# A change to a kernel

A Trainium2 kernel in raw Bass. Each change is traced through the code before it is run; then its result is given, and at the end why.

## The inputs

From the reference program:

~~~python
D_MODEL = 2048
BATCH = 1
SEQ = 256
DEPTH = 1
GRID_W = 64
CTX_LEN = 256
EPS = 1e-6
F32 = jnp.float32
SSD_D_INNER = 2048
SSD_HEADDIM = 64
SSD_HEADS = SSD_D_INNER // SSD_HEADDIM
SSD_GROUPS = 4
SSD_STATE = 128
SSD_CHUNK = 128
SSD_CONV = 5
SSD_GN = SSD_GROUPS * SSD_STATE
SSD_XBC = SSD_D_INNER + 2 * SSD_GN
HY_WIDTH = 2048
HY_ORDER = 2
HY_SHORT = 3
HY_EMB = 33
HY_BANDS = (HY_EMB - 1) // 2
HY_FILTER_HIDDEN = 64
HY_DECAY_TARGET = 1e-2
HY_FAST_DECAY_PCT = 0.3
HY_SLOW_DECAY_PCT = 1.5
N_BRANCH = 2
COL_Z = 0
COL_XBC = COL_Z + SSD_D_INNER
COL_DT = COL_XBC + SSD_XBC
COL_HY = COL_DT + 2 * SSD_HEADS
COL_GATE = COL_HY + (HY_ORDER + 1) * HY_WIDTH
IN_COLS = COL_GATE + N_BRANCH * D_MODEL
MOE_GROUPS = 4
MOE_PER_GROUP = 4
MOE_EXPERTS = MOE_GROUPS * MOE_PER_GROUP
MOE_HIDDEN = 512
MOE_TOPK = 2
kernel_name = 'hybrid_ssd_hyena_hmoe_dit_block'
~~~

The reference program's inputs, by name, type and shape:

~~~text
x: float32 [1, 256, 2048]
c: float32 [1, 2048]
ctx: float32 [1, 256, 2048]
c_ctx: float32 [2048]
ada_w: float32 [1, 2048, 12288]
ada_b: float32 [1, 12288]
norm1_g: float32 [1, 2048]
w_in: float32 [1, 2048, 15424]
ssd_conv_w: float32 [1, 5, 3072]
ssd_conv_b: float32 [1, 3072]
ssd_dt_bias: float32 [1, 2, 32]
ssd_a_log: float32 [1, 2, 32]
ssd_d: float32 [1, 32]
ssd_norm_g: float32 [1, 2048]
w_ssd_out: float32 [1, 2048, 2048]
hy_conv_w: float32 [1, 3, 6144]
hy_conv_b: float32 [1, 6144]
hy_f_w1: float32 [1, 33, 64]
hy_f_b1: float32 [1, 64]
hy_f_freq1: float32 [1, 64]
hy_f_w2: float32 [1, 64, 64]
hy_f_b2: float32 [1, 64]
hy_f_freq2: float32 [1, 64]
hy_f_w3: float32 [1, 64, 8192]
hy_bias: float32 [1, 2, 2048]
w_hy_out: float32 [1, 2048, 2048]
gate_b: float32 [1, 4096]
w_o: float32 [1, 2048, 2048]
norm2_g: float32 [1, 2048]
moe_w_rg: float32 [1, 2048, 4]
moe_b_rg: float32 [1, 4]
moe_w_re: float32 [1, 2048, 16]
moe_b_re: float32 [1, 16]
moe_w_gate: float32 [1, 16, 2048, 512]
moe_w_up: float32 [1, 16, 2048, 512]
moe_w_down: float32 [1, 16, 512, 2048]
final_g: float32 [2048]
~~~

## The kernel

This version passes the check below. Parts that the changes do not touch are left out, as marked.

~~~python
import math
from contextlib import ExitStack
import numpy as np
import concourse.bass as bass
from concourse import mybir
F32 = mybir.dt.float32
F32R = mybir.dt.float32r
ACT = mybir.ActivationFunctionType
ALU = mybir.AluOpType
AX_X = mybir.AxisListType.X
ds = bass.ds
P = 128
D = 2048
L = 256
KT = D // P
# ... lines 16 to 19 left out
HEADS, HDIM, GROUPS, STATE, CONV = 32, 64, 4, 128, 5
GH = HEADS // GROUPS
GC = GH * HDIM
XBC = D + 2 * GROUPS * STATE
XB = D + GROUPS * STATE
COL_XBC = D
COL_DT = COL_XBC + XBC
COL_HY = COL_DT + 2 * HEADS
HY_SHORT = 3
COL_GATE = COL_HY + 3 * D
FILT, EMB = 64, 33
# ... lines 31 to 33 left out
RAW, HL = 8, 4
# ... lines 35 to 42 left out
VEC_AT, _n = {}, 0
for _name, _rows in VEC_ROWS:
    VEC_AT[_name] = _n
    _n += _rows
VEC_N = _n
# ... lines 48 to 68 left out
    at = L / 2 - 0.5 - n
# ... lines 70 to 81 left out
class Steps:
    def __init__(self, sem):
        self.sem, self.base, self.i, self.per, self.local = sem, 0, None, 0, 0
# ... lines 85 to 88 left out
    def at(self, back=0):
        n = self.base + self.local - back
        return n if self.i is None else self.i * self.per + n
    def own(self, eng, ins):
        eng.wait_ge(self.sem, self.inc(ins))
    def enter(self, i, per, start=0):
        self.base, self.local, self.i, self.per = self.base + self.local - start * per, 0, i, per
# ... lines 96 to 102 left out
class Stream:
    def __init__(self, k, sem):
        self.k, self.done = k, 0
        self.full = [sem(f"raw_full{s}") for s in range(RAW)]
        self.w_used, self.hi_ready, self.lo_ready = sem("w_used"), sem("hi_ready"), sem("lo_ready")
        self.base = 0
    def slot(self, j, a):
        return self.k.raw[:, j % RAW, :].rearrange("p (a n) -> p a n", a=a)
    def hi(self, j, a):
        return self.k.w_hi[:, j % HL, :].rearrange("p (a n) -> p a n", a=a)
    def lo(self, j, a):
        return self.k.w_lo[:, j % HL, :].rearrange("p (a n) -> p a n", a=a)
    def load(self, sp, j, src):
# ... lines 116 to 122 stand in the diff
                if last and j + RAW >= per and following is None:
                    continue
                sp.wait_ge(used, i * per + (j + 1 + base))
                if j + RAW < per:
                    self.load(sp, j, src(i, j + RAW))
                elif last:
                    self.load(sp, j, following(j + RAW - per))
# ... lines 130 to 136 stand in the diff
        self.wait_full(act, i, per, j)
        act.wait_ge(self.w_used, i * per + (j + 1 + self.base))
        act.activation(self.k.w_hi[:, j % HL, :], self.k.raw[:, j % RAW, :], ACT.Copy).then_inc(self.hi_ready, 1)
    def split_lo(self, dve, i, per, j):
        dve.wait_ge(self.hi_ready, i * per + (j + 1 + self.base))
        dve.tensor_tensor(self.k.w_lo[:, j % HL, :], self.k.raw[:, j % RAW, :],
                          self.k.w_hi[:, j % HL, :].bitcast(F32), ALU.subtract).then_inc(self.lo_ready, 1)
def mm3(pe, out, lhs, rhs, start, stop):
    pe.matmul(out, lhs[0], rhs[0], start=start, stop=False)
    pe.matmul(out, lhs[0], rhs[1], start=False, stop=False)
    return pe.matmul(out, lhs[1], rhs[0], start=False, stop=stop)
def build(nc, io, consts):
    ctx = ExitStack()
    with ctx:
# ... lines 151 to 153 left out
        def place(name, shape, dt=F32, at=None):
            size = -(-4 * int(np.prod(shape[1:])) // 32) * 32
            where = addr[0] if at is None else at
            t = nc.alloc_sbuf_tensor_at(name, list(shape), dt, offset=where)
            assert where + size <= end, (name, where + size - end)
            if at is None:
                addr[0] += size
            k.where[name] = (where, where + size)
            return t
        def after(name):
            return k.where[name][1]
        def sem(name):
            return ctx.enter_context(nc.semaphore(name))
        def sems(phase, *names):
            return [sem(f"{phase}_{n}") for n in names]
        k.where = {}
        k.pool_turn = sem("pool_turn")
        k.own = Steps(sem("dve_own"))
        k.psum = [ctx.enter_context(nc.psum_tensor(f"bank{b}", [P, 512], F32)) for b in range(8)]
        k.raw = place("raw", [P, RAW, SUB])
        k.w_hi = place("w_hi", [P, HL, SUB], F32R)
        k.w_lo = place("w_lo", [P, HL, SUB], F32R)
        h_both = place("h", [P, 2, 2, KT, L], F32R)
        k.h_hi, k.h_lo = h_both[:, 0], h_both[:, 1]
# ... lines 178 to 181 left out
        k.ident, k.upper, k.lower, k.below, k.above, k.ones = (k.tri[:, n, :] for n in range(6))
        k.vcol = place("vcol", [P, VEC_SLOTS * P])
        k.modc = place("modc", [P, 2, KT, 2])
        k.cpad = place("cpad", [P, KT, 32])
        k.small = place("small", [P, 64])
        k.hmid = place("hmid", [P, L])
        free = addr[0]
        st = Stream(k, sem)
# ... lines 190 to 192 left out
        ada_w = wview(io["ada_w"][0])
        w_in = wview(io["w_in"][0])
        def ada_src(i, j):
            return ada_w[:, j // 2:j // 2 + 1, ds(i * D + (j % 2) * SUB, SUB)]
        def ada_strips(pe, bank, j, w):
            kt = j // 2
            for n in range(2):
                strip = 2 * (j % 2) + n
                mm = pe.matmul(bank[32 * strip:32 * strip + 32, :], k.cpad[:, kt, :], w[:, 0, n * 512:(n + 1) * 512],
                               start=(kt == 0), stop=(kt == KT - 1))
            return mm
# ... lines 204 to 209 left out
        def xbc_src(i, j):
            return col_src(w_in, COL_XBC, 512, i, j)
        def z_src(i, j):
            return row_src(w_in, 0, GC, i, j)
# ... lines 214 to 233 stand in the diff
                sp.dma_start(k.tri[:], consts["tri"]).then_inc(s.in_c, 16)
                for name, n in VEC_ROWS:
                    a = io[name][0] if io[name].ndim > 1 else io[name]
                    flat = a if a.ndim == 1 else (
                        a.rearrange("a n -> (a n)"))
                    src = flat[0:n * P].rearrange("(r m) -> r m", m=P)
                    r = 0
                    while r < n:
                        g = VEC_AT[name] + r
                        m = min(n - r, P - g % P)
                        sp.dma_start(rows[g % P:g % P + m, g // P, :], src[r:r + m, :]
# ... lines 245 to 253 stand in the diff
                pool.dma_start(toks[:, 0:TT, :], io["x"][0].rearrange("(t p) d -> p t d", p=P)).then_inc(s.in_tok, 16)
                pool.dma_start(toks[:, TT:2 * TT, :],
                               io["ctx"][0].rearrange("(t p) d -> p t d", p=P)).then_inc(s.in_tok, 16)
                pool.dma_start(feats[:], consts["feats"]).then_inc(s.in_small, 16)
                pool.dma_start(fw1[:], io["hy_f_w1"][0]).then_inc(s.in_small, 16)
                for half in range(2):
                    rows_ = slice(half * FILT, (half + 1) * FILT)
                    pool.dma_start(fw2[rows_, :], io["hy_f_w2"][0]).then_inc(s.in_small, 16)
# ... lines 262 to 322 stand in the diff
                        act.wait_ge(own.sem, own.at())
                    own.inc(act.activation(junk[:], toks[:, t, :], ACT.Square,
# ... lines 325 to 355 stand in the diff
                    own.own(dve, dve.tensor_scalar(farg[:, 1, :], farg[:, 1, :], -ROT, None, ALU.add))
                    own.own(dve, dve.scalar_tensor_tensor(out=farg[:, 0, :], in0=farg[:, 1, :], scalar=-6.28125,
                                                          in1=farg[:, 0, :], op0=ALU.mult, op1=ALU.add))
                    own.own(dve, dve.scalar_tensor_tensor(out=farg[:, 0, :], in0=farg[:, 1, :],
                                                          scalar=-(2 * math.pi - 6.28125),
# ... lines 361 to 366 stand in the diff
                dve.wait_ge(s.norm, 2)
                own.own(dve, dve.reciprocal(k.small[:, 12:16], k.small[:, 8:12]))
                for t in range(4):
                    ins = dve.tensor_scalar(toks[:, t, :], toks[:, t, :], k.small[:, 12 + t:13 + t], None, ALU.mult)
                    own.own(dve, ins)
# ... lines 372 to 418 stand in the diff
        adr = place("p3_ad", [P, 4, 64], at=after("p3_dt"))
        bc = place("p3_bc", [P, 5, HEADS], at=after("p3_ad"))
        assert after("p2_acc") <= k.where["p3_dt"][0]
        halves = place("p2_halves", [P, 64], at=after("p3_bc"))
# ... lines 423 to 460 stand in the diff
                    for t in range(4):
                        mm = pe.matmul(k.psum[7][:, t * 64:(t + 1) * 64], dtx[:, t * P:(t + 1) * P], halves[:],
                                       start=True, stop=True)
                    mm.then_inc(s.dt_tok, 1)
                def decay_sums():
                    pe.wait_ge(s.dts, 1)
# ... lines 467 to 483 left out
                    whole = k.psum[7][:, 256:320].rearrange("p (d h) -> p d h", d=2)
                    for d, (first, second) in enumerate(((3, 2), (2, 3))):
# ... lines 486 to 492 stand in the diff
                        j = 4 * p + q
                        pe.wait_ge(st.lo_ready, i * 8 + j + 1 + st.base)
                        for c in range(2):
                            for kk in range(4):
                                kt = 4 * q + kk
                                w = (st.hi(j, 4)[:, kk, c * P:(c + 1) * P], st.lo(j, 4)[:, kk, c * P:(c + 1) * P])
                                h = ((k.h_hi[:, :, kt, :], k.h_lo[:, :, kt, :]) if both else
# ... lines 500 to 506 stand in the diff
                    pe.wait_ge(s.tok_copied, i * 4 + 2 * p + 2)
                    for c in range(2):
                        for t in range(4):
# ... lines 510 to 525 stand in the diff
            def _(act):
                act.sem_inc(s.padded, 4)
                act.sem_inc(s.silud, 2)
                act.wait_ge(s.zeroed, 1)
                def copy_out(i, p, both):
                    act.wait_ge(st.w_used, i * 8 + 4 * p + 4 + HL + st.base)
                    act.wait_ge(s.conved, i * 4 + 2 * p + 2)
                    for c in range(2):
# ... lines 534 to 539 left out
                        ins.then_inc(s.padded, 1)
                def silu(i, p, both):
                    act.wait_ge(s.conved, i * 4 + 2 * p + 4)
                    if both:
                        act.wait_ge(s.turned, i * 4 + 2 * p + 2)
                    for c in range(2):
                        dst = k.xbc_act[:, 2 * p + c, :] if both else k.ct[:, 2 * p + c, :]
                        x = acc[:, c, 0:XPAD].rearrange("p (r n) -> p r n", r=ROWS)[:, :, 0:GRID_W]
                        ins = act.activation(dst[:, 0:L].rearrange("p (r n) -> p r n", r=ROWS), x, ACT.Silu)
# ... lines 549 to 557 stand in the diff
                    act.wait_ge(s.soft, 1)
                    act.activation(u4[:, 1, :], dtr[:].rearrange("p t n -> p (t n)"), ACT.Abs).then_inc(s.act, 1)
                    act.wait_ge(s.act, 2)
                    act.activation(u4[:, 1, :], u4[:, 1, :], ACT.Exp, scale=-1.0).then_inc(s.act, 1)
                    act.wait_ge(s.soft, 2)
                    act.activation(u4[:, 2, :], u4[:, 3, :], ACT.Ln).then_inc(s.act, 1)
                def decay_exps():
                    act.wait_ge(s.rest, 1)
# ... lines 566 to 595 stand in the diff
                copy_out(5, 1, False)
                silu(5, 1, False)
            @block.vector
            def _(dve):
                own = k.own
                dve.sem_inc(s.conved, 2)
                dve.sem_inc(s.tok_copied, 4)
                def conv(i, p, both):
                    dve.wait_ge(s.padded, i * 4 + 2 * p + 6)
                    dve.wait_ge(s.silud, i * 4 + 2 * p + 2)
# ... lines 606 to 612 left out
                    for tap in range(1, CONV):
                        for c in range(2):
                            dve.wait_ge(own.sem, own.at(1))
# ... lines 616 to 620 left out
                    dve.wait_ge(own.sem, own.at())
                    dve.sem_inc(s.conved, 2)
                def tokens(i, p):
                    for c in range(2):
                        dve.wait_ge(s.turned, i * 4 + 2 * p + c + 5)
# ... lines 626 to 637 stand in the diff
                    dve.wait_ge(s.bc, 48)
                    dt3 = dtr[:]
# ... lines 640 to 643 left out
                    dve.sem_inc(s.soft, 1)
                    dve.wait_ge(s.act, 3)
                    own.own(dve, dve.tensor_scalar(u4[:, 3, :], u4[:, 1, :], 1.0, None, ALU.add))
                    dve.sem_inc(s.soft, 1)
# ... lines 648 to 661 left out
                    dve.sem_inc(s.dts, 1)
                def decay_rest():
                    dve.wait_ge(s.sums, 1)
                    own.own(dve, dve.tensor_copy(u4[:, 0, 0:64], k.psum[7][:, 256:320]))
                    own.own(dve, dve.scalar_tensor_tensor(
                        out=ex[:, 4:6, :], in0=k.psum[6][:, 256:384].rearrange("p (t n) -> p t n", t=2), scalar=-1.0,
                        in1=u4[:, 0, 0:64].unsqueeze(1).to_broadcast([P, 2, 64]), op0=ALU.mult, op1=ALU.add))
# ... lines 669 to 696 stand in the diff
                conv(5, 1, False)
        st.done += 48
        st.base += 48
        ch, cl = k.where["h_hi"][0] + 4 * KT * L, k.where["h_lo"][0] + 4 * KT * L
# ... lines 701 to 725 left out
        ada_b = io["ada_b"][0:1, 2 * D:]
        ada_rows = nc.dram_tensor("ada_rows", (1, 4 * D), F32, kind="Internal").ap()
        k.ada_rows = ada_rows[0]
        with nc.Block() as block:
# ... lines 730 to 750 left out
            def _(pe):
                with pe.Fori(0, GROUPS) as g:
                    def ada(part):
                        if part == 0:
                            pe.wait_ge(s.ada_row, g + 1)
                        for j in range(4 * part, 4 * part + 4):
                            st.wait_full(pe, g, 32, j)
                            ada_strips(pe, k.psum[0], j, st.slot(j, 1)).then_inc(s.ada_used, 1)
# ... lines 759 to 779 left out
                    def between(z):
# ... lines 781 to 811 left out
            def _(act):
                act.sem_inc(s.ada_row, 1)
                with act.Fori(0, GROUPS) as g:
# ... lines 815 to 818 left out
                    def spans_b(z):
                        if z >= 2:
                            act.wait_ge(s.between, g * 4 + z - 1)
                        for h in range(4):
                            col = 4 * (z % 2) + h + HEADS
                            ins = act.activation(spans[z % 2][:, 1, h, :], k.above, ACT.Copy,
                                                 scale=adr[:, z // 2, ds(g * GH + col, 1)])
# ... lines 826 to 936 left out
        (z.gate, z.yz, z.sq, z.ms, z.root, z.scaled, z.turned, z.full, z.hi, z.lo, z.sig, z.kept, z.kept0) = sems(
            "p4", "gate", "yz", "sq", "ms", "root", "scaled", "turned", "full", "hi", "lo", "sig", "kept", "kept0")
        def gate_out_src(half, w_out):
            def src(i, j):
# ... lines 941 to 993 left out
        with nc.Block() as block:
# ... lines 995 to 998 left out
            def _(pool):
                pool.wait_ge(z.lo, GROUPS)
                pool.memset(pad[:], 0.0).then_inc(s.zeroed, 1)
                def load_filter(n):
# ... lines 1003 to 1005 left out
                    cols = slice((n // 2) * 512, (n // 2) * 512 + 512)
# ... lines 1007 to 1047 left out
            def _(pe):
# ... lines 1049 to 1061 left out
                def z_turn(i):
# ... lines 1063 to 1065 left out
                    for c in range(4):
                        for t in range(TT):
                            tr = pe.transpose(k.psum[2 + c // 2][:, (c % 2) * L + t * P:(c % 2) * L + (t + 1) * P],
                                              gz[:, t, c * P:(c + 1) * P], k.ident)
                    tr.then_inc(z.turned, 1)
                def quarter(n, q, banks, a):
                    pe.wait_ge(st.lo_ready, n + 1 + st.base)
                    for c in range(2):
                        for kk in range(4):
                            kt = 4 * q + kk
                            cols = slice(c * P, (c + 1) * P)
# ... lines 1077 to 1104 left out
                def project(b):
# ... lines 1106 to 1154 left out
                def turn(n):
                    pe.wait_ge(s.folded, n + 1)
                    if n % 2 == 0 and n:
                        pe.wait_ge(s.full, n // 2)
                    for part in range(2):
                        for c in range(4):
                            tr = pe.transpose(k.psum[4 + part][:, c * P:(c + 1) * P], fold[:, c, part, :], k.ident)
                    tr.then_inc(s.turned, 1)
# ... lines 1163 to 1454 left out
                def lows(i):
                    dve.wait_ge(s.hi, i + 1)
                    own.own(dve, dve.tensor_tensor(k.ys_lo[:, 4 * i:4 * i + 4, :], x2[:],
                                                   k.ys_hi[:, 4 * i:4 * i + 4, :].bitcast(F32), ALU.subtract))
# ... lines 1459 to 1509 left out
        LIGHT = MG - 1
# ... lines 1511 to 1518 left out
        pick = place("pick", [P, TT, LIGHT * P], at=gt1_at)
# ... lines 1520 to 1532 left out
        first = nc.alloc_sbuf_tensor_at("first", [P, MG], mybir.dt.int32, offset=after("halves8"))
# ... lines 1534 to 1543 left out
        most, rest, sel = k.small[:, 52:56], k.small[:, 56:60], k.small[:, 40:52].rearrange("p (q g) -> p q g", q=LIGHT)
# ... lines 1545 to 1548 left out
        (s.gated, s.merged, s.in_b, s.in_c, s.in_g, s.hi9, s.lo9, s.read, s.xd) = sems(
            "p7", "gated", "merged", "in_b", "in_c", "in_g", "hi9", "lo9", "read", "xd")
# ... lines 1551 to 1925 left out
                def silu(e):
                    act.wait_ge(st.w_used, gate_slab(e, 7) + 1 + HL + st.base)
                    if e:
                        act.wait_ge(s.hidt, e)
                    for t in range(tiles_of(e)):
                        ins = act.activation(sg[:, t, :], k.psum[t][:], ACT.Copy if little(e) else ACT.Silu)
                    ins.then_inc(s.silud, 1)
# ... lines 1933 to 2343 left out
def kernel(**inputs):
# ... lines 2345 to 2348 left out
    for name, value in inputs.items():
# ... lines 2350 to 2353 left out
        io[name] = nc.dram_tensor("in_" + name, a.shape, F32, kind="ExternalInput").ap()
# ... lines 2355 to 2357 left out
    io["out"] = nc.dram_tensor("out", (1, L, D), F32, kind="ExternalOutput").ap()
# ... lines 2359 to 2361 left out
~~~

## The check

Each version is built for the chip and then run in the instruction-level simulator with its race detector on. The run must end, and the outputs must be finite and agree with the reference within bounds. A version can fail by a data race, a semaphore race, a deadlock, NaN or inf, wrong values, a read of memory that it has not written, or a refusal by the build. The simulator fills memory that was never written with NaN and refuses most reads of bytes that still belong to an earlier tile.

## Change 1, to the kernel above

~~~diff
--- before.py
+++ after.py
@@ -116,7 +116,7 @@
         sp.dma_start(self.slot(j, src.shape[1]), src).then_inc(self.full[j % RAW], 16)
     def wait_full(self, eng, i, per, j):
         eng.wait_ge(self.full[j % RAW], i * (16 * per // RAW) + 16 * (self.done // RAW + j // RAW + 1))
-    def feed(self, sp, iters, per, src, used, following):
+    def feed(self, sp, iters, per, src, used, following, start=0):
         base = self.base if used is self.lo_ready else 0
         def one(i, last):
             for j in range(per):
@@ -130,7 +130,7 @@
                 else:
                     self.load(sp, j, src(i + 1, j + RAW - per))
         if iters > 1:
-            with sp.Fori(0, iters - 1) as i:
+            with sp.Fori(start, iters - 1) as i:
                 one(i, False)
         one(iters - 1, True)
     def split_hi(self, act, i, per, j):
@@ -214,20 +214,36 @@
         toks = place("p1_toks", [P, 4, D], at=free)
         mrow = place("p1_mrow", [P, 2, 512], at=after("p1_toks"))
         rows = place("p1_rows", [P, VEC_SLOTS, P], at=after("p1_mrow"))
-        junk = place("p1_junk", [P, D], at=k.where["h_lo"][0])
+        junk = place("p1_junk", [P, D], at=k.where["h_hi"][0])
         feats = place("p1_feats", [EMB, 2 * L], at=after("p1_rows"))
         fw1 = place("p1_fw1", [EMB, FILT], at=after("p1_feats"))
         fw2 = place("p1_fw2", [P, FILT], at=after("p1_fw1"))
         fvec = place("p1_fvec", [P, 4], at=after("p1_fw2"))
         farg = place("p1_farg", [P, 2, L], at=after("p1_fvec"))
         full = place("p1_full", [P, 4, 512], at=k.where["p1_toks"][0])
-        xt = place("p1_xt", [P, KT, 2 * L], at=k.where["w_hi"][0])
-        assert after("p1_xt") <= after("w_lo")
+        xt = place("p1_xt", [P, 2, KT, L], at=k.where["h_lo"][0])
+        k.xb = place("xb", [P, 4, XB], at=free)
+        k.ct = place("ct", [P, GROUPS, L], at=after("xb"))
+        k.xbc_act = place("xbc_act", [P, 4, 512], at=after("ct"))
+        wdt = place("wdt", [P, KT, 2 * HEADS], at=after("xbc_act"))
+        wdt_s = place("p1_wdt_s", [P, KT, P], F32R, at=after("wdt"))
+        assert after("p1_farg") <= k.where["wdt"][0]
+        strip_sum = k.small[:, 16:18]
         s = Box()
-        (s.in_rows, s.in_c, s.in_tok, s.in_small, s.colT, s.cols, s.cact, s.raw_used, s.mrow, s.mT, s.mod, s.act, s.h1mm, s.h1arg, s.hm, s.tokT, s.xt, s.fulls, s.hi, s.lo, s.norm) = sems(
+        (s.in_rows, s.in_c, s.in_tok, s.in_small, s.colT, s.cols, s.cact, s.raw_used, s.mrow, s.mT, s.mod, s.act, s.h1mm, s.h1arg, s.hm, s.tokT, s.xt, s.fulls, s.hi, s.lo, s.norm,
+         s.wdt, s.dt_hi, s.dt_lo) = sems(
             "p1", "in_rows", "in_c", "in_tok", "in_small", "colT", "cols", "cact", "raw_used", "mrow", "mT", "mod", "act",
-            "h1mm", "h1arg", "hm", "tokT", "xt", "fulls", "hi", "lo", "norm")
+            "h1mm", "h1arg", "hm", "tokT", "xt", "fulls", "hi", "lo", "norm", "wdt", "dt_hi", "dt_lo")
+        PER_GROUP, GROUPS1, AHEAD = 9, KT // 2, 3
+        k.steps_done = sem("p1_steps_done")
+        def first_src(n):
+            g, r = n // PER_GROUP, n % PER_GROUP
+            if r == 0:
+                return w_in[:, 2 * g:2 * g + 2, COL_XBC:COL_XBC + 512]
+            half, q = (r - 1) // 4, (r - 1) % 4
+            return ada_w[:, 4 * q:4 * q + 4, half * D + g * 256:half * D + (g + 1) * 256]
         ROT = 1.5 * 2.0 ** 23
+        st.done += 64
         with nc.Block() as block:
             @block.sync
             def _(sp):
@@ -245,9 +261,15 @@
                                      ).then_inc(s.in_c if name in ("c", "c_ctx") else s.in_rows, 16)
                         r += m
                     if name == "c_ctx":
-                        for j in range(RAW):
-                            st.load(sp, j, ada_src(0, j))
-                st.feed(sp, 2, 32, ada_src, s.raw_used, lambda j: xbc_src(0, j))
+                        for n in range(RAW):
+                            st.load(sp, n, first_src(n))
+                for n in range(RAW, PER_GROUP * GROUPS1 + RAW):
+                    g, r = (n - RAW) // PER_GROUP, (n - RAW) % PER_GROUP
+                    if r == 0:
+                        sp.wait_ge(st.lo_ready, g + 1)
+                    else:
+                        sp.wait_ge(s.raw_used, 8 * g + r)
+                    st.load(sp, n, first_src(n) if n < PER_GROUP * GROUPS1 else xbc_src(1, n - PER_GROUP * GROUPS1))
             n_rows_dma = sum((VEC_AT[n] + m - 1) // P - VEC_AT[n] // P + 1 for n, m in VEC_ROWS[2:])
             @block.gpsimd
             def _(pool):
@@ -262,61 +284,103 @@
                     for n, name in enumerate(["hy_f_b1", "hy_f_freq1", "hy_f_b2", "hy_f_freq2"]):
                         pool.dma_start(fvec[rows_, n:n + 1],
                                        io[name].rearrange("a m -> m a")).then_inc(s.in_small, 16)
+                pool.dma_start(wdt[:], w_in[:, :, COL_DT:COL_HY]).then_inc(s.wdt, 16)
             @block.tensor
             def _(pe):
+                pe.sem_inc(st.w_used, HL)
                 pe.wait_ge(s.in_c, 48)
                 pe.transpose(k.psum[4][:, 0:2 * KT], rows[0:2 * KT, 0, :], k.tri[0:2 * KT, 0, 0:2 * KT]).then_inc(s.colT, 1)
                 pe.wait_ge(s.cact, 1)
-                def ada(i, slabs):
-                    for j in slabs:
-                        st.wait_full(pe, i, 32, j)
-                        ada_strips(pe, k.psum[i], j, st.slot(j, 1)).then_inc(s.raw_used, 1)
-                def columns(i):
-                    pe.wait_ge(s.mrow, i + 1)
-                    out = k.psum[7][:, i * 32:(i + 1) * 32].rearrange("p (b v n) -> p b v n", b=4, v=2)
-                    pick = k.ident.rearrange("p (n m) -> p m n", m=32)[:, 0:2, :]
+                def ada(g):
+                    if g >= 2:
+                        pe.wait_ge(s.mrow, g - 1)
+                    bank = k.psum[4 + 2 * (g % 2)]
+                    for r in range(1, PER_GROUP):
+                        n = PER_GROUP * g + r
+                        half, q = (r - 1) // 4, (r - 1) % 4
+                        pe.wait_ge(st.full[n % RAW], 16 * (n // RAW + 1))
+                        for m in range(4):
+                            mm = pe.matmul(bank[32 * m:32 * m + 32, half * 256:(half + 1) * 256], k.cpad[:, 4 * q + m, :],
+                                           st.slot(n, 4)[:, m, :], start=(q == 0), stop=(q == 3))
+                        mm.then_inc(s.raw_used, 1)
+                def columns(g):
+                    pe.wait_ge(s.mrow, g + 1)
+                    if g:
+                        pe.wait_ge(s.mod, 2 * g - 1)
+                    if g in (0, 3):
+                        pe.wait_ge(s.h1arg, 2 if g else 1)
                     for b in range(4):
-                        mm = pe.matmul(out[:, b, :, :], mrow[:, i, b * P:(b + 1) * P], pick, start=True, stop=True)
+                        mm = pe.matmul(k.psum[7][:, g * 8 + 2 * b:g * 8 + 2 * b + 2], mrow[:, g % 2, b * P:(b + 1) * P],
+                                       strip_sum, start=True, stop=True)
                     mm.then_inc(s.mT, 1)
                 def tokens(kt):
-                    if kt == 0:
-                        pe.wait_ge(s.norm, 4)
-                    if kt >= 2:
-                        pe.wait_ge(s.xt, kt - 1)
+                    if kt >= 4:
+                        pe.wait_ge(s.xt, kt - 3)
                     for t in range(4):
-                        tr = pe.transpose(k.psum[2 + kt % 2][:, t * P:(t + 1) * P],
+                        tr = pe.transpose(k.psum[kt % 4][:, t * P:(t + 1) * P],
                                           toks[:, t, kt * P:(kt + 1) * P], k.ident)
                     tr.then_inc(s.tokT, 1)
-                ada(0, range(16))
+                def project(g):
+                    pe.wait_ge(st.lo_ready, g + 1)
+                    pe.wait_ge(s.lo, 2 * g + 2)
+                    for kk in range(2):
+                        kt = 2 * g + kk
+                        h = k.h_hi[:, :, kt, :], k.h_lo[:, :, kt, :]
+                        for c in range(4):
+                            cols = slice(c * P, (c + 1) * P)
+                            mm = mm3(pe, k.psum[c][:], (st.hi(g, 2)[:, kk, cols], st.lo(g, 2)[:, kk, cols]), h,
+                                     kt == 0, kt == KT - 1)
+                    mm.then_inc(st.w_used, 1)
+                    for kt in (2 * g, 2 * g + 1):
+                        pe.matmul(k.psum[5][:], wdt_s[:, kt, :], k.h_hi[:, :, kt, :], start=(kt == 0), stop=False)
+                        mm = pe.matmul(k.psum[5][:], wdt_s[:, kt, :], k.h_lo[:, :, kt, :], start=False, stop=(kt == KT - 1))
+                    if g == GROUPS1 - 1:
+                        mm.then_inc(k.steps_done, 1)
+                ada(0)
                 pe.wait_ge(s.in_rows, 16 * n_rows_dma)
                 for g in range(VEC_SLOTS):
                     m = min(P, VEC_N - g * P)
-                    pe.transpose(k.psum[4][:, g * P:g * P + m], rows[0:m, g, :],
+                    pe.transpose(k.psum[5][:, g * P:g * P + m], rows[0:m, g, :],
                                  k.tri[0:m, 0, 0:m]).then_inc(s.colT, 1)
                 pe.wait_ge(s.in_small, 16 * 12)
                 for half in range(2):
-                    mm = pe.matmul(k.psum[5][half * FILT:(half + 1) * FILT, 0:L], fw1[:],
+                    mm = pe.matmul(k.psum[7][half * FILT:(half + 1) * FILT, 256:512], fw1[:],
                                    feats[:, half * L:(half + 1) * L], start=True, stop=True)
                 mm.then_inc(s.h1mm, 1)
-                ada(0, range(16, 32))
-                pe.wait_ge(s.hm, 1)
-                for half in range(2):
-                    rows_ = slice(half * FILT, (half + 1) * FILT)
-                    mm = pe.matmul(k.psum[6][rows_, 0:L], fw2[rows_, :], k.hmid[rows_, :], start=True, stop=True)
-                mm.then_inc(s.h1mm, 1)
+                ada(1)
+                pe.wait_ge(s.norm, 4)
                 for kt in range(KT):
-                    ada(1, range(2 * kt, 2 * kt + 2))
                     tokens(kt)
-                    if kt == 7:
-                        columns(0)
-                columns(1)
+                columns(0)
+                pe.wait_ge(s.xt, KT)
+                pe.wait_ge(s.cols, 4)
+                pe.wait_ge(s.dt_lo, 1)
+                for g in range(2, GROUPS1):
+                    ada(g)
+                    columns(g - 1)
+                    project(g - 2)
+                    if g == 3:
+                        pe.wait_ge(s.hm, 1)
+                        pe.wait_ge(s.mod, 5)
+                        for half in range(2):
+                            rows_ = slice(half * FILT, (half + 1) * FILT)
+                            mm = pe.matmul(k.psum[7][rows_, 256:512], fw2[rows_, :], k.hmid[rows_, :], start=True, stop=True)
+                        mm.then_inc(s.h1mm, 1)
+                columns(GROUPS1 - 1)
+                project(GROUPS1 - 2)
+                project(GROUPS1 - 1)
             @block.scalar
             def _(act):
                 own = Steps(s.act)
-                act.wait_ge(s.cols, 2)
+                def slab_high(m):
+                    act.wait_ge(st.full[m], 16 * (m + 1))
+                    act.wait_ge(st.w_used, m + 1)
+                    act.activation(k.w_hi[:, m % HL, :], k.raw[:, m, :], ACT.Copy).then_inc(st.hi_ready, 1)
+                act.wait_ge(s.cols, 3)
                 act.activation(k.cpad[:, :, 0:2].rearrange("p kt v -> p v kt"),
                                k.vcol[:, VEC_AT["c"]:VEC_AT["c"] + 2 * KT].rearrange("p (v kt) -> p v kt", v=2),
                                ACT.Silu).then_inc(s.cact, 1)
+                slab_high(0)
                 act.wait_ge(s.in_tok, 32)
                 for t in range(4):
                     if t:
@@ -325,31 +389,45 @@
                                            accum_out=k.small[:, t:t + 1]))
                 act.wait_ge(s.norm, 1)
                 act.activation(k.small[:, 8:12], k.small[:, 4:8], ACT.Sqrt).then_inc(s.norm, 1)
-                act.wait_ge(s.h1arg, 1)
-                act.activation(k.hmid[:], farg[:, 0, :], ACT.Sin).then_inc(s.hm, 1)
-                act.wait_ge(s.h1arg, 2)
-                act.activation(k.hmid[:], farg[:, 0, :], ACT.Sin).then_inc(s.hm, 1)
+                slab_high(1)
+                act.wait_ge(s.wdt, 16)
+                act.activation(wdt_s[:, :, 0:64], wdt[:], ACT.Copy).then_inc(s.dt_hi, 1)
                 for kt in range(KT):
                     act.wait_ge(s.tokT, kt + 1)
-                    act.activation(xt[:, kt, :], k.psum[2 + kt % 2][:], ACT.Copy).then_inc(s.xt, 1)
-                act.wait_ge(s.mod, 4)
-                act.wait_ge(s.xt, KT)
-                for kt in range(KT):
-                    for v in range(2):
-                        ins = act.activation(k.h_hi[:, v, kt, :], xt[:, kt, v * L:(v + 1) * L], ACT.Identity,
-                                             bias=k.modc[:, 0, kt, v:v + 1], scale=k.modc[:, 1, kt, v:v + 1])
-                    ins.then_inc(s.hi, 1)
+                    act.activation(xt[:, :, kt, :], k.psum[kt % 4][:].rearrange("p (v n) -> p v n", v=2),
+                                   ACT.Copy).then_inc(s.xt, 1)
+                for g in range(GROUPS1):
+                    if g and g + 1 < GROUPS1:
+                        slab_high(g + 1)
+                    if g in (0, 4):
+                        act.wait_ge(s.h1arg, 1 if g == 0 else 2)
+                        act.activation(k.hmid[:], farg[:, 0, :], ACT.Sin).then_inc(s.hm, 1)
+                    act.wait_ge(s.mod, 2 * g + 2)
+                    for kt in (2 * g, 2 * g + 1):
+                        for v in range(2):
+                            ins = act.activation(k.h_hi[:, v, kt, :], xt[:, v, kt, :], ACT.Identity,
+                                                 bias=k.modc[:, 0, kt, v:v + 1], scale=k.modc[:, 1, kt, v:v + 1])
+                        ins.then_inc(s.hi, 1)
+                for j in range(AHEAD):
+                    st.split_hi(act, 1, 8, j)
             @block.vector
             def _(dve):
                 own = k.own
                 dve.memset(k.cpad[:], 0.0).then_inc(s.cols, 1)
+                dve.wait_ge(s.in_c, 48)
+                dve.tensor_reduce(strip_sum, k.ident.rearrange("p (n m) -> p m n", m=32)[:, 0:2, :], AX_X,
+                                  ALU.add).then_inc(s.cols, 1)
                 dve.wait_ge(s.colT, 1)
                 dve.tensor_copy(k.vcol[:, 0:2 * KT], k.psum[4][:, 0:2 * KT]).then_inc(s.cols, 1)
-                def mod_rows(i):
-                    dve.wait_ge(s.raw_used, i * 32 + 32)
-                    dve.tensor_copy(mrow[:, i, :], k.psum[i][:]).then_inc(s.mrow, 1)
+                def slab_low(m):
+                    dve.wait_ge(st.hi_ready, m + 1)
+                    dve.tensor_tensor(k.w_lo[:, m % HL, :], k.raw[:, m, :], k.w_hi[:, m % HL, :].bitcast(F32),
+                                      ALU.subtract).then_inc(st.lo_ready, 1)
+                def mod_rows(g):
+                    dve.wait_ge(s.raw_used, 8 * g + 8)
+                    dve.tensor_copy(mrow[:, g % 2, :], k.psum[4 + 2 * (g % 2)][:]).then_inc(s.mrow, 1)
                 def sine_argument(bank, b, freq):
-                    own.own(dve, dve.tensor_scalar(farg[:, 0, :], bank[:, 0:L], fvec[:, b:b + 1],
+                    own.own(dve, dve.tensor_scalar(farg[:, 0, :], bank, fvec[:, b:b + 1],
                                                    fvec[:, freq:freq + 1], ALU.add, ALU.mult))
                     own.own(dve, dve.tensor_scalar(farg[:, 1, :], farg[:, 0, :], 1.0 / (2 * math.pi), None, ALU.mult))
                     own.own(dve, dve.tensor_scalar(farg[:, 1, :], farg[:, 1, :], ROT, None, ALU.add))
@@ -361,6 +439,7 @@
                                                           in1=farg[:, 0, :], op0=ALU.mult, op1=ALU.add))
                     own.own(dve, dve.tensor_scalar(farg[:, 0, :], farg[:, 0, :], math.pi, -math.pi, ALU.min, ALU.max))
                     dve.sem_inc(s.h1arg, 1)
+                slab_low(0)
                 dve.wait_ge(s.act, 4)
                 dve.tensor_scalar(k.small[:, 4:8], k.small[:, 0:4], 1.0 / D, EPS, ALU.mult,
                                   ALU.add).then_inc(s.norm, 1)
@@ -372,47 +451,57 @@
                 dve.sem_inc(s.norm, 2)
                 dve.wait_ge(s.colT, 1 + VEC_SLOTS)
                 dve.wait_ge(s.cact, 1)
-                dve.tensor_copy(k.vcol[:, 0:VEC_N], k.psum[4][:, 0:VEC_N]).then_inc(s.cols, 1)
+                dve.tensor_copy(k.vcol[:, 0:VEC_N], k.psum[5][:, 0:VEC_N]).then_inc(s.cols, 1)
+                dve.wait_ge(s.dt_hi, 1)
+                dve.tensor_tensor(wdt_s[:, :, 64:P], wdt[:], wdt_s[:, :, 0:64].bitcast(F32),
+                                  ALU.subtract).then_inc(s.dt_lo, 1)
+                mod_rows(0)
+                slab_low(1)
                 dve.wait_ge(s.h1mm, 1)
-                sine_argument(k.psum[5], 0, 1)
-                dve.wait_ge(s.h1mm, 2)
-                sine_argument(k.psum[6], 2, 3)
-                mod_rows(0)
+                sine_argument(k.psum[7][:, 256:512], 0, 1)
                 mod_rows(1)
-                dve.wait_ge(s.mT, 2)
-                m = k.psum[7][:, 0:4 * KT].rearrange("p (h b v n) -> p h v n b", h=2, b=4, v=2)
-                bias = k.vcol[:, VEC_AT["ada_b"]:VEC_AT["ada_b"] + 2 * KT].rearrange("p (h n b) -> p h n b", h=2, b=4)
-                for v in range(2):
-                    dve.tensor_tensor(k.modc[:, :, :, v].rearrange("p h (n b) -> p h n b", b=4), m[:, :, v, :, :], bias,
+                bias = k.vcol[:, VEC_AT["ada_b"]:VEC_AT["ada_b"] + 2 * KT].rearrange("p (h kt) -> p h kt", h=2)
+                gain = k.vcol[:, VEC_AT["norm1_g"]:VEC_AT["norm1_g"] + KT]
+                def mod_columns(g):
+                    dve.wait_ge(s.mT, g + 1)
+                    if g == 0:
+                        dve.wait_ge(s.cols, 4)
+                    two = slice(2 * g, 2 * g + 2)
+                    m = k.psum[7][:, g * 8:(g + 1) * 8].rearrange("p (h b v) -> p h b v", h=2, b=2)
+                    dve.tensor_tensor(k.modc[:, :, two, :], m, bias[:, :, two].unsqueeze(3).to_broadcast([P, 2, 2, 2]),
                                       ALU.add).then_inc(s.mod, 1)
-                dve.wait_ge(s.mod, 2)
-                gain = k.vcol[:, VEC_AT["norm1_g"]:VEC_AT["norm1_g"] + KT]
-                for v in range(2):
-                    dve.scalar_tensor_tensor(out=k.modc[:, 1, :, v], in0=k.modc[:, 1, :, v], scalar=1.0,
-                                             in1=gain, op0=ALU.add, op1=ALU.mult).then_inc(s.mod, 1)
-                dve.wait_ge(s.mod, 4)
-                dve.wait_ge(s.cols, 3)
-                dve.wait_ge(s.xt, KT)
+                    dve.wait_ge(s.mod, 2 * g + 1)
+                    dve.scalar_tensor_tensor(out=k.modc[:, 1, two, :], in0=k.modc[:, 1, two, :], scalar=1.0,
+                                             in1=gain[:, two].unsqueeze(2).to_broadcast([P, 2, 2]), op0=ALU.add,
+                                             op1=ALU.mult).then_inc(s.mod, 1)
+                    dve.wait_ge(s.mod, 2 * g + 2)
                 def modulated(kt):
                     if kt >= 4:
                         dve.wait_ge(s.lo, kt - 3)
                     for v in range(2):
-                        dve.tensor_scalar(full[:, kt % 4, v * L:(v + 1) * L], xt[:, kt, v * L:(v + 1) * L],
+                        dve.tensor_scalar(full[:, kt % 4, v * L:(v + 1) * L], xt[:, v, kt, :],
                                           k.modc[:, 1, kt, v:v + 1], k.modc[:, 0, kt, v:v + 1],
                                           ALU.mult, ALU.add).then_inc(s.fulls, 1)
-                modulated(0)
-                for kt in range(KT):
-                    if kt + 1 < KT:
-                        modulated(kt + 1)
+                def lows(kt):
                     dve.wait_ge(s.fulls, 2 * kt + 2)
                     dve.wait_ge(s.hi, kt + 1)
                     dve.tensor_tensor(k.h_lo[:, :, kt, :], full[:, kt % 4, :].rearrange("p (v n) -> p v n", v=2),
                                       k.h_hi[:, :, kt, :].bitcast(F32), ALU.subtract).then_inc(s.lo, 1)
-        st.done += 64
-        k.xb = place("xb", [P, 4, XB], at=free)
-        k.ct = place("ct", [P, GROUPS, L], at=after("xb"))
-        k.xbc_act = place("xbc_act", [P, 4, 512], at=after("ct"))
-        wdt = place("wdt", [P, KT, 2 * HEADS], at=after("xbc_act"))
+                dve.wait_ge(s.xt, KT)
+                for g in range(GROUPS1):
+                    if g == 3:
+                        dve.wait_ge(s.h1mm, 2)
+                        sine_argument(k.psum[7][:, 256:512], 2, 3)
+                    if g and g + 1 < GROUPS1:
+                        slab_low(g + 1)
+                        mod_rows(g + 1)
+                    mod_columns(g)
+                    for kt in (2 * g, 2 * g + 1):
+                        modulated(kt)
+                    for kt in (2 * g, 2 * g + 1):
+                        lows(kt)
+                for j in range(AHEAD):
+                    st.split_lo(dve, 1, 8, j)
         pad = place("p2_pad", [P, 2, XPAD + CPAD], at=after("wdt"))
         acc = place("p2_acc", [P, 2, CH_XC], at=after("p2_pad"))
         dtr = place("p3_dt", [P, 4, 64], at=after("wdt") + 6 * 4 * GC)
@@ -423,38 +512,28 @@
         dtx = place("p2_dtx", [P, 512], at=k.where["wdt"][0])
         ex = place("p3_ex", [P, 8, 64], at=after("p2_dtx"))
         u4 = place("p2_u", [P, 4, 256], at=k.where["ct"][0])
-        wdt_s = place("p2_wdt_s", [P, KT, P], F32R, at=free + 4 * 512)
         s = Box()
         (s.padded, s.conved, s.silud, s.turned, s.tok_copied, s.zeroed,
-         s.wdt, s.bc, s.dt_hi, s.dt_lo, s.dt_mm, s.dt_sb, s.dt_tok, s.soft, s.act, s.dts, s.sums, s.rest,
+         s.bc, s.dt_sb, s.dt_tok, s.soft, s.act, s.dts, s.sums, s.rest,
          s.exps) = sems(
-            "p2", "padded", "conved", "silud", "turned", "tok_copied", "zeroed", "wdt", "bc", "dt_hi", "dt_lo", "dt_mm",
+            "p2", "padded", "conved", "silud", "turned", "tok_copied", "zeroed", "bc",
             "dt_sb", "dt_tok", "soft", "act", "dts", "sums", "rest", "exps")
         with nc.Block() as block:
             @block.sync
             def _(sp):
-                sp.dma_start(wdt[:], w_in[:, :, COL_DT:COL_HY]).then_inc(s.wdt, 16)
                 sp.dma_start(bc[:, 0:2, :], io["ssd_dt_bias"].rearrange("a b h -> a (b h)")[0]
                              .partition_broadcast(P).rearrange("p (b h) -> p b h", b=2)).then_inc(s.bc, 16)
                 sp.dma_start(bc[:, 2:4, :], io["ssd_a_log"].rearrange("a b h -> a (b h)")[0]
                              .partition_broadcast(P).rearrange("p (b h) -> p b h", b=2)).then_inc(s.bc, 16)
                 sp.dma_start(bc[:, 4, :], io["ssd_d"][0].partition_broadcast(P)).then_inc(s.bc, 16)
-                st.feed(sp, 6, 8, xbc_src, st.lo_ready, lambda j: ada_src(2, j))
+                st.feed(sp, 6, 8, xbc_src, st.lo_ready, lambda j: ada_src(2, j), start=1)
             @block.gpsimd
             def _(pool):
                 pool.memset(pad[:], 0.0).then_inc(s.zeroed, 1)
                 pool.tensor_tensor(halves[:], k.ident[:, 0:64], k.ident[:, 64:P], ALU.add).then_inc(s.zeroed, 1)
             @block.tensor
             def _(pe):
-                pe.sem_inc(st.w_used, HL)
                 pe.sem_inc(s.turned, 4)
-                def steps():
-                    pe.wait_ge(s.dt_lo, 1)
-                    for kt in range(KT):
-                        pe.matmul(k.psum[5][:], wdt_s[:, kt, :], k.h_hi[:, :, kt, :], start=(kt == 0), stop=False)
-                        mm = pe.matmul(k.psum[5][:], wdt_s[:, kt, :], k.h_lo[:, :, kt, :], start=False,
-                                       stop=(kt == KT - 1))
-                    mm.then_inc(s.dt_mm, 1)
                 def step_tokens():
                     pe.wait_ge(s.zeroed, 2)
                     pe.wait_ge(s.dt_sb, 1)
@@ -486,7 +565,7 @@
                         pe.matmul(whole[:, d, :], k.ones, a[:, first, d, :], start=True, stop=False)
                         mm = pe.matmul(whole[:, d, :], k.ones, a[:, second, d, :], start=False, stop=True)
                     mm.then_inc(s.sums, 1)
-                def project(i, p, both, between=()):
+                def project(i, p, both, between):
                     pe.wait_ge(s.padded, i * 4 + 2 * p + 2)
                     n = 512 if both else L
                     for q in range(4):
@@ -500,7 +579,7 @@
                                      (k.h_hi[:, 0, kt, :], k.h_lo[:, 0, kt, :]))
                                 mm = mm3(pe, k.psum[2 * p + c][:, 0:n], w, h, kt == 0, kt == KT - 1)
                         mm.then_inc(st.w_used, 1)
-                        if q < len(between):
+                        if q in between:
                             between[q]()
                 def turn(i, p):
                     pe.wait_ge(s.silud, i * 4 + 2 * p + 4)
@@ -510,16 +589,21 @@
                             tr = pe.transpose(k.psum[4 + 2 * p + c][:, t * P:(t + 1) * P],
                                               k.xbc_act[:, 2 * p + c, t * P:(t + 1) * P], k.ident)
                         tr.then_inc(s.turned, 1)
+                def first_turn():
+                    pe.wait_ge(s.dt_sb, 1)
+                    turn(0, 0)
+                def second_turn():
+                    pe.wait_ge(s.exps, 1)
+                    turn(0, 1)
                 def body(i, first=False, last=False):
-                    project(i, 0, not last, (steps, step_tokens) if first else ())
+                    project(i, 0, not last, {0: step_tokens, 2: first_turn, 3: decay_sums} if first else {})
                     if not first:
                         turn(i - 1, 1)
-                    project(i, 1, not last, (decay_sums,) if first else ())
+                    project(i, 1, not last, {1: second_turn} if first else {})
                     if not last:
                         turn(i, 0)
-                body(0, first=True)
-                pe.wait_ge(s.exps, 1)
-                with pe.Fori(1, 5) as i:
+                body(1, first=True)
+                with pe.Fori(2, 5) as i:
                     body(i)
                 body(5, last=True)
             @block.scalar
@@ -549,9 +633,6 @@
                         if both:
                             ins = act.activation(dst[:, L:2 * L], acc[:, c, XPAD:XPAD + L], ACT.Silu)
                         ins.then_inc(s.silud, 1)
-                def step_highs():
-                    act.wait_ge(s.wdt, 16)
-                    act.activation(wdt_s[:, :, 0:64], wdt[:], ACT.Copy).then_inc(s.dt_hi, 1)
                 def softplus():
                     act.wait_ge(s.bc, 48)
                     act.activation(bc[:, 2:4, :], bc[:, 2:4, :], ACT.Exp).then_inc(s.act, 1)
@@ -566,30 +647,33 @@
                     for a, b in ((0, 4), (6, 8)):
                         act.activation(ex[:, a:b, :].rearrange("p n h -> p (n h)"), k.psum[6][:, a * 64:b * 64], ACT.Exp)
                     act.activation(ex[:, 4:6, :], ex[:, 4:6, :], ACT.Exp).then_inc(s.exps, 1)
-                def body(i, first=False, last=False):
+                def body(i, last=False):
                     st.split_hi(act, i, 8, 0)
-                    if not first:
-                        silu(i - 1, 0, True)
+                    silu(i - 1, 0, True)
                     for j in (1, 2):
                         st.split_hi(act, i, 8, j)
-                        if first and j == 1:
-                            step_highs()
-                    if not first:
-                        copy_out(i - 1, 1, True)
+                    copy_out(i - 1, 1, True)
                     for j in (3, 4):
                         st.split_hi(act, i, 8, j)
-                    if not first:
-                        silu(i - 1, 1, True)
-                    st.split_hi(act, i, 8, 5)
-                    if first:
-                        softplus()
-                    st.split_hi(act, i, 8, 6)
+                    silu(i - 1, 1, True)
+                    for j in (5, 6):
+                        st.split_hi(act, i, 8, j)
                     copy_out(i, 0, not last)
                     st.split_hi(act, i, 8, 7)
-                    if first:
-                        decay_exps()
-                body(0, first=True)
-                with act.Fori(1, 5) as i:
+                act.wait_ge(st.w_used, 8 + HL)
+                copy_out(0, 0, True)
+                st.split_hi(act, 1, 8, 3)
+                silu(0, 0, True)
+                copy_out(0, 1, True)
+                st.split_hi(act, 1, 8, 4)
+                softplus()
+                st.split_hi(act, 1, 8, 5)
+                silu(0, 1, True)
+                st.split_hi(act, 1, 8, 6)
+                decay_exps()
+                st.split_hi(act, 1, 8, 7)
+                copy_out(1, 0, True)
+                with act.Fori(2, 5) as i:
                     body(i)
                 body(5, last=True)
                 silu(5, 0, False)
@@ -626,12 +710,8 @@
                         dve.tensor_copy(k.xb[:, :, ds(i * 512 + (2 * p + c) * P, P)],
                                         k.psum[4 + 2 * p + c][:].rearrange("p (t n) -> p t n", t=4)
                                         ).then_inc(s.tok_copied, 1)
-                def step_lows():
-                    dve.wait_ge(s.dt_hi, 1)
-                    dve.tensor_tensor(wdt_s[:, :, 64:P], wdt[:], wdt_s[:, :, 0:64].bitcast(F32),
-                                      ALU.subtract).then_inc(s.dt_lo, 1)
                 def step_copy():
-                    dve.wait_ge(s.dt_mm, 1)
+                    dve.wait_ge(k.steps_done, 1)
                     dve.tensor_copy(dtx[:], k.psum[5][:]).then_inc(s.dt_sb, 1)
                 def softplus():
                     dve.wait_ge(s.dt_tok, 1)
@@ -669,28 +749,30 @@
                     dve.tensor_scalar(ex[:, 4:6, :], ex[:, 4:6, :], 0.0, None, ALU.min).then_inc(s.rest, 1)
                     dve.wait_ge(s.exps, 1)
                     own.own(dve, dve.tensor_tensor(ex[:, 2:6, :], ex[:, 2:6, :], dtr[:], ALU.mult))
-                def body(i, first=False, last=False):
+                def body(i, last=False):
                     for j in range(4):
                         st.split_lo(dve, i, 8, j)
-                        if first and j == 1:
-                            step_lows()
-                    if not first:
-                        tokens(i - 1, 0)
-                        conv(i - 1, 1, True)
-                    else:
-                        step_copy()
+                    tokens(i - 1, 0)
+                    conv(i - 1, 1, True)
                     for j in range(4, 8):
                         st.split_lo(dve, i, 8, j)
-                        if first and j == 5:
-                            softplus()
-                    if not first:
-                        tokens(i - 1, 1)
+                    tokens(i - 1, 1)
                     conv(i, 0, not last)
-                    if first:
-                        decay_rest()
-                body(0, first=True)
-                with dve.Fori(1, 5) as i:
-                    own.enter(i, 20, 1)
+                step_copy()
+                conv(0, 0, True)
+                st.split_lo(dve, 1, 8, 3)
+                softplus()
+                st.split_lo(dve, 1, 8, 4)
+                conv(0, 1, True)
+                tokens(0, 0)
+                st.split_lo(dve, 1, 8, 5)
+                decay_rest()
+                st.split_lo(dve, 1, 8, 6)
+                st.split_lo(dve, 1, 8, 7)
+                tokens(0, 1)
+                conv(1, 0, True)
+                with dve.Fori(2, 5) as i:
+                    own.enter(i, 20, 2)
                     body(i)
                     own.leave(5)
                 body(5, last=True)
~~~

### Trace

1. Hunks, in order.
 - `feed` gains `start`.
 - `junk` moves to h_hi, `xt` to h_lo as `[P,2,KT,L]`. `xb`, `ct`, `xbc_act`, `wdt` and `wdt_s` are placed before phase 1. New `strip_sum`; sems wdt, dt_hi, dt_lo, steps_done; `st.done += 64` moves earlier.
 - SP streams 72 slabs, 9 per group, then 8 xbc slabs.
 - The pool queue loads wdt.
 - PE: ada in banks 4/6, columns and filter in 7, tokens in 0-3, `project` in 0-3 and 5.
 - ACT and DVE gain slab splits, and modulation goes per group.
 - Phase 2 starts at i=1; the i=0 tail is written out by hand.

2. Space. From `free`: xb 40960 B, ct 4096, xbc_act 8192, so wdt starts at 53248, wdt_s at 57344 and ends at 65536. toks plus mrow take 36864; rows and the small tiles follow, guarded by the assert against wdt. dtr starts at 57344+12288=69632, past wdt_s. xt is 32768 B, exactly h_lo. The p1 and p2 semaphore totals are unchanged: four added, four dropped.

3. Do slot and count agree? Slab n=9g is in slot g, fill 9g//8+1=g+1, and `slab_high` waits `16 * (m + 1)`. Slab 72 is slot 0's tenth fill, 160; `wait_full(1,8,0)` asks 16+16*(8+0+1)=160. Loads total 72+40=112=64+48, and lo_ready ends at 8+40=48. These agree.

4. Raw slot reuse: load n waits for slab n-8. n=8 waits lo_ready 1, n=9 raw_used 1, n=71 lo_ready 8, n=79 raw_used 64. lo_ready follows both the ACT and the DVE read, so no read is left open.

5. Does the stream deadlock? ada(g)'s last slab, 9g+8, needs `slab_low(g)`. DVE runs slab_low(0) early, slab_low(1) before `mod_rows(1)`, and slab_low(g+1) before mod_rows(g+1) thereafter. slab_high(4) needs w_used 5, that is 4+project(0), which PE issued in its g=2 trip. slab_high(7) needs 8, project(3), issued in trip 5, before ada(7). At PE g=2: mrow 1 is met, ada(2) ends once slab_low(2) (DVE trip 1) is done, columns(1) needs mod 1 from trip 0, project(0) needs lo 2 from trip 0. At g=3, `s.mod, 5` comes from mod_columns(2), fed by columns(2) just before; DVE waits h1mm 2 only in trip 3, and columns(3) waits h1arg 2 afterwards. Last: columns(7) needs mod 13, project(7) lo 16. No cycle.

6. PSUM. Bank 4 takes the c transpose; ACT waits cols 3 before cact, so ada(0) follows that copy. ada(g) waits mrow g-1 before reusing its bank. The half-1 `start` clears bits in quadrant m only after half 0 has finished four steps. The Trainium skill says `first_mm` clears bits but leaves the data, so half 0 stays readable. Bank 5 moves from vcol to project after cols 4. Banks 0-3 move from tokens to project after `s.xt, KT`. Bank 7: columns(g) waits mod 2g-1, and the filter waits are in step 5. All shared banks are ordered.

7. Arithmetic of the new ada. Strip m sums kt=4q+m, q=0..3; rows 32m+v hold vector v, the rest zero from cpad. strip_sum[p,v] sums ident[p,32n+v] over n, so it is 1 where p%32==v, and the matmul adds the four strips. Column pairs b=0,1 are half 0, b=2,3 half 1, matching `(h b v)` and kt=2g,2g+1. Is strip_sum ready at columns(0)? PE passed cact, which followed cols 3, so all three cols increments had landed. mrow reuse: mod_rows(g+1) follows mod_columns(g-1), hence columns(g-1). The values match.

8. xt over h_lo. `lows(kt)` overwrites xt[:, :, kt, :] after hi kt+1 (ACT's reads) and fulls 2kt+2 (DVE's reads). ACT's own read of xt follows mod, which DVE raises only after xt KT. junk in h_hi: ACT writes h_hi after norm and mod, which follow s.act 4. `full` over toks is written after xt KT. The filter: farg is rewritten after h1mm 2, which follows hm 1; hmid is rewritten after h1arg 2, which follows the fw2 matmul. Closed.

9. project(g): hi/lo slot g%4, `[P,2,512]`, block c into bank c, which is the old 2p+c. lo 2g+2 covers h_hi and h_lo. w_used rises to 12. The three early splits need 9, 10, 11, met by projects 4, 5, 6. wdt_s is complete at dt_lo 1. Operands are F32R tiles with F32R partners; banks hold 512 fp32 columns. Legal.

10. Does pad, at `after("wdt")`, collide with wdt_s? Pool memsets pad at the start of phase 2, while PE reads wdt_s last in phase 1, with no printed semaphore between. The passing kernel had the same shape: DVE's last `lows` read `full` at free..8192, and ACT wrote wdt_s at free+2048 in the next block after waiting only on DMA, w_used and pool. Those waits do not involve DVE, so the block boundary itself must order engines there. The exact mechanism is not printed; for PE it is taken as an engine-wide boundary. The bank-5 copy has its own `k.steps_done` wait.

11. Phase 2 opening. ACT waits w_used 12, and copy_out(0,0) takes padded to 6. DVE step_copy, then conv(0,0) gives conved 4. PE project(1,0) needs padded 6 and lo_ready 9 to 11 (ready), then 12 from split_lo 3. split_hi 4 needs w_used 13, from q=0. softplus needs dt_tok after q=0; step_tokens needs dt_sb, already raised. first_turn needs silud 4 from silu(0,0). decay_sums needs dts. project(1,1) needs padded 8; second_turn needs exps and silud 6. decay_exps follows split_hi 6 (w_used 15, q=2) and rest, which needs sums. tokens(0,1) needs turned 7 and 8; conv(1,0) needs padded 10 and silud 6. All are met without a cycle.

12. Banks here: turn(0,0) writes 4 and 5 after dt_sb; turn(0,1) writes 6 and 7 after exps, which follows rest and thus DVE's reads. project(1,p) follows copy_out(0,p).

13. `own.enter(i, 20, 2)` subtracts 40 and i=2 adds 40, so the count continues. The body of `leave` is left out, but its argument 5 still matches the loop end. feed from i=1 waits 8+j+1 and loads i+1.

14. Weighing: no wait, slot or bank came out wrong. The riskiest new access is the pad memset over wdt_s, closed by the block boundary as step 10 infers it; next is h_lo over xt, closed by `dve.wait_ge(s.hi, kt + 1)`. The forecast is a pass.

Verdict before the run: it passes the check (chance of passing: 82 in 100).

### Result

The version passed the check. It also gave the right result on a Trainium2 chip.

## Why change 1 passed

A near version deadlocked:

~~~text
DeadlockException: Deadlock detected!
simulate(): machine quiescent with 52 timeline(s) still parked — deadlock:
  core 0 I-100: parked on SemWait { wait: SyncWait { sync_type: semaphore, id: 112, ant_name: Some("lo_ready"), wait_mode: sem_ge_imm, wait_value: Some(1), wait_reg: None }, receive_overhead_ns: 0 }
  core 0 I-1110: parked on SemWait { wait: SyncWait { sync_type: semaphore, id: 117, ant_name: Some("p1_colT"), wait_mode: sem_ge_imm, wait_value: Some(5), wait_reg: None }, receive_overhead_ns: 11 }
[cut]
~~~

From that version to this one (the hunks that bear on the fault; 2 others are left out):

~~~diff
--- before.py
+++ after.py
@@ -368,8 +373,13 @@
             def _(act):
                 own = Steps(s.act)
+                def slab_high(m):
+                    act.wait_ge(st.full[m], 16 * (m + 1))
+                    act.wait_ge(st.w_used, m + 1)
+                    act.activation(k.w_hi[:, m % HL, :], k.raw[:, m, :], ACT.Copy).then_inc(st.hi_ready, 1)
                 act.wait_ge(s.cols, 3)
                 act.activation(k.cpad[:, :, 0:2].rearrange("p kt v -> p v kt"),
                                k.vcol[:, VEC_AT["c"]:VEC_AT["c"] + 2 * KT].rearrange("p (v kt) -> p v kt", v=2),
                                ACT.Silu).then_inc(s.cact, 1)
+                slab_high(0)
                 act.wait_ge(s.in_tok, 32)
                 for t in range(4):
@@ -380,4 +390,5 @@
                 act.wait_ge(s.norm, 1)
                 act.activation(k.small[:, 8:12], k.small[:, 4:8], ACT.Sqrt).then_inc(s.norm, 1)
+                slab_high(1)
                 act.wait_ge(s.wdt, 16)
                 act.activation(wdt_s[:, :, 0:64], wdt[:], ACT.Copy).then_inc(s.dt_hi, 1)
@@ -386,10 +397,7 @@
                     act.activation(xt[:, :, kt, :], k.psum[kt % 4][:].rearrange("p (v n) -> p v n", v=2),
                                    ACT.Copy).then_inc(s.xt, 1)
-                def slab_high(m):
-                    act.wait_ge(st.full[m], 16 * (m + 1))
-                    act.wait_ge(st.w_used, m + 1)
-                    act.activation(k.w_hi[:, m % HL, :], k.raw[:, m, :], ACT.Copy).then_inc(st.hi_ready, 1)
                 for g in range(GROUPS1):
-                    slab_high(g)
+                    if g and g + 1 < GROUPS1:
+                        slab_high(g + 1)
                     if g in (0, 4):
                         act.wait_ge(s.h1arg, 1 if g == 0 else 2)
@@ -412,4 +420,8 @@
                 dve.wait_ge(s.colT, 1)
                 dve.tensor_copy(k.vcol[:, 0:2 * KT], k.psum[4][:, 0:2 * KT]).then_inc(s.cols, 1)
+                def slab_low(m):
+                    dve.wait_ge(st.hi_ready, m + 1)
+                    dve.tensor_tensor(k.w_lo[:, m % HL, :], k.raw[:, m, :], k.w_hi[:, m % HL, :].bitcast(F32),
+                                      ALU.subtract).then_inc(st.lo_ready, 1)
                 def mod_rows(g):
                     dve.wait_ge(s.raw_used, 8 * g + 8)
@@ -428,4 +440,5 @@
                     own.own(dve, dve.tensor_scalar(farg[:, 0, :], farg[:, 0, :], math.pi, -math.pi, ALU.min, ALU.max))
                     dve.sem_inc(s.h1arg, 1)
+                slab_low(0)
                 dve.wait_ge(s.act, 4)
                 dve.tensor_scalar(k.small[:, 4:8], k.small[:, 0:4], 1.0 / D, EPS, ALU.mult,
@@ -444,4 +457,5 @@
                                   ALU.subtract).then_inc(s.dt_lo, 1)
                 mod_rows(0)
+                slab_low(1)
                 dve.wait_ge(s.h1mm, 1)
                 sine_argument(k.psum[7][:, 256:512], 0, 1)
@@ -474,21 +488,17 @@
                     dve.tensor_tensor(k.h_lo[:, :, kt, :], full[:, kt % 4, :].rearrange("p (v n) -> p v n", v=2),
                                       k.h_hi[:, :, kt, :].bitcast(F32), ALU.subtract).then_inc(s.lo, 1)
-                def slab_low(m):
-                    dve.wait_ge(st.hi_ready, m + 1)
-                    dve.tensor_tensor(k.w_lo[:, m % HL, :], k.raw[:, m, :], k.w_hi[:, m % HL, :].bitcast(F32),
-                                      ALU.subtract).then_inc(st.lo_ready, 1)
                 dve.wait_ge(s.xt, KT)
                 for g in range(GROUPS1):
-                    if g >= 1 and g + 1 < GROUPS1:
+                    if g == 3:
+                        dve.wait_ge(s.h1mm, 2)
+                        sine_argument(k.psum[7][:, 256:512], 2, 3)
+                    if g and g + 1 < GROUPS1:
+                        slab_low(g + 1)
                         mod_rows(g + 1)
                     mod_columns(g)
-                    slab_low(g)
                     for kt in (2 * g, 2 * g + 1):
                         modulated(kt)
                     for kt in (2 * g, 2 * g + 1):
                         lows(kt)
-                    if g == 3:
-                        dve.wait_ge(s.h1mm, 2)
-                        sine_argument(k.psum[7][:, 256:512], 2, 3)
                 for j in range(AHEAD):
                     st.split_lo(dve, 1, 8, j)
~~~

The easiest place to break is the ring of raw slabs at the start. Group 0's strips need slabs 1 to 8. Slab 8 reuses slot 0, and SP loads it only after `sp.wait_ge(st.lo_ready, g + 1)` with value 1. PE leaves `ada(0)` only once slab 8 has landed, and the row transposes that raise `colT` to 5 come after it.

So `slab_low(0)` must run on DVE ahead of `dve.wait_ge(s.colT, 1 + VEC_SLOTS)`, fed by `slab_high(0)` on ACT ahead of its token copies, which wait on PE's transposes. This version puts both there.

The near version ran both inside the `GROUPS1` loops, behind `s.xt` on DVE and the token copies on ACT. Its message shows two waits of the ring: I-100 parked on `lo_ready` 1 is likely SP's load of slab 8, and I-1110 on `p1_colT` 5 likely DVE's wait. PE, by the code, is held in `ada(0)`.

`slab_high(1)` and `slab_low(1)` do the same for slab 17, the last of `ada(1)`, loaded after `lo_ready` 2 and needed before any token transpose (that later stop was not run). From group 2 on, `slab_low(g + 1)` stands ahead of `mod_rows(g + 1)`. The rule comes from the code's queue order and waits; the message confirms the hang.

The trace in hindsight. The forecast was right. Step 5 decided it: slab 9g+8 needs `slab_low(g)`, and "DVE runs slab_low(0) early" names the order that the near version lacked, though not the `colT` wait that makes early necessary. Recounted: slab 72 waits for 160, load 71 for `lo_ready` 8, load 79 for `raw_used` 64, and `w_used` reaches 12 before phase 2.

Step 10 rested on an inferred boundary between blocks for the `pad` memset over `wdt_s`; the mechanism is not printed. The race detector's silence and the right result on the chip settle that doubt for this program. Step 13 also leaned on `leave`, which is left out.

To carry over. When a load stream is reordered so that one queue frees slots through another engine's work, trace the first reused slot: the instruction that frees it must stand, on its own engine, before any wait that depends on the slab to be loaded there.
